# A change to a kernel

A Trainium2 kernel in raw Bass. Each change is traced through the code before it is run; then its result is given, and at the end why.

## The inputs

From the reference program:

~~~python
D_MODEL = 1024
BATCH = 1
SEQ = 256
DEPTH = 1
NSA_HEADS = 8
NSA_KV_GROUPS = 2
NSA_HPG = NSA_HEADS // NSA_KV_GROUPS
NSA_HEAD_DIM = 64
CMP_BLOCK = 32
CMP_STRIDE = 16
CMP_HIDDEN = 256
SLC_BLOCK = 64
SLC_COUNT = 16
WINDOW = 512
Q_BLOCK = 128
ROPE_THETA = 500000.0
ROPE_DIM = NSA_HEAD_DIM // 4
RET_HEADS = 4
RET_HEAD_DIM = 128
RET_CHUNK = 128
RET_ROT_BASE = 10000.0
MLP_HIDDEN = 4 * D_MODEL
NORM_EPS = 1e-6
NEG = -1e30
BIG = 1e30
NSA_Q_W = NSA_HEADS * NSA_HEAD_DIM
NSA_KV_W = NSA_KV_GROUPS * NSA_HEAD_DIM
RET_W = RET_HEADS * RET_HEAD_DIM
IN_SIZES = (NSA_Q_W, NSA_KV_W, NSA_KV_W, NSA_KV_W, NSA_KV_W, NSA_KV_W, NSA_KV_W, 3 * NSA_HEADS,
            RET_W, RET_W, RET_W, RET_W, D_MODEL, D_MODEL)
IN_WIDTH = sum(IN_SIZES)
MEM_LEN = 256
EPS = 1e-6
CHUNK = 64
SSD_D_INNER = D_MODEL
SSD_HEAD_DIM = 64
SSD_HEADS = SSD_D_INNER // SSD_HEAD_DIM
SSD_GROUPS = 2
SSD_STATE = 128
SSD_CONV = 4
SSD_CONV_CH = SSD_D_INNER + 2 * SSD_GROUPS * SSD_STATE
DT_MIN = 1e-3
def setup_inputs(seed=0):
    out = dict(first_inputs(seed))
    for name, value in second_inputs(seed + 1).items():
        if name != "x":
            out[name + "_2"] = value
    return out
def setup_inputs(seed=0):
    import zlib
    import numpy as np
    out = dict(_drawn_inputs(seed))
    spreads = {}
    factors = {'norm_mix': 2.808,
     'cmp_pos_k': 8.0,
     'cmp_pos_v': 2.811,
     'norm_mix_2': 2.838,
     'ssd_conv_b_2': 4.543,
     'ssd_norm_2': 5.445,
     'gla_b_a_2': 8.0,
     'gla_norm_2': 8.0,
     'norm_xattn_2': 8.0,
     'norm_mem_2': 8.0,
     'norm_ffn_2': 12.1,
     'norm_final_2': 8.011,
     'ssd_D_2': 8.0}
    for name, (base, spread) in spreads.items():
        noise = np.random.default_rng([zlib.crc32(name.encode()), seed]).standard_normal(out[name].shape)
        drawn = base * np.exp(spread * noise) if base else spread * noise
        out[name] = __import__('jax').numpy.asarray(drawn.astype(out[name].dtype))
    for name, factor in factors.items():
        out[name] = (out[name] * factor).astype(out[name].dtype)
    return out
~~~

## The kernel

This version passes the check below. Parts that the changes do not touch are left out, as marked.

~~~python
import math
from collections import deque, namedtuple
from contextlib import ExitStack
import numpy as np
import concourse.bass as bass
import concourse.mybir as mybir
F32 = mybir.dt.float32
F32R = mybir.dt.float32r
I32 = mybir.dt.int32
ALU = mybir.AluOpType
ACT = mybir.ActivationFunctionType
AX = mybir.AxisListType
P = 128
D = 1024
EPS = 1e-6
NEG = -1e30
RAW = 4
PARTS = 5
TILE = 1024
ROOM = 28100
NEVER = 1 << 30
# ... lines 22 to 26 left out
SEMS = (
    "x00", "x01", "x10", "x11", "gain", "ident", "consts", "decay", "cols", "rows", "pos", "w1k", "w1v", "w2k", "w2v", "wa2", "mem", "out",
    "pe", "hi", "lo",
    "act_step", "dve_step", "pool_step",
# ... lines 31 to 37 stand in the diff
    "px_max", "px", "mk_hi", "mk_lo", "mv_hi", "qx_hi", "pxT_hi", "ox_hi", "last_row", "before", "last_sum", "out_act", "out_rows",
)
Group = namedtuple("Group", "bank at use")
class Tile:
    def __init__(self, i, srcs, k, n, raw, h, l):
# ... lines 43 to 49 stand in the diff
    for name, n in sizes.items():
        out[name] = (at, n)
        at += n
    return out, at
# ... lines 54 to 57 left out
def chunks(v, n):
    return v.rearrange("p (c n) -> p c n", c=n)
class Room:
    def __init__(self, tensor, at):
        self.tensor, self.at = tensor, at
# ... lines 63 to 66 left out
def build(nc, a, out):
    with ExitStack() as ctx:
        def sbuf(name, shape, dt=F32):
            return ctx.enter_context(nc.sbuf_tensor(name, shape, dt))
        raws, parts = sbuf("raws", [P, RAW, TILE]), sbuf("parts", [P, PARTS, 2, TILE], F32R)
        consts, cols = sbuf("consts", [P, offsets(CONSTS)[1]]), sbuf("cols", [P, offsets(COLS)[1]])
        rows, posi = sbuf("rows", [P, offsets(ROWS)[1]]), sbuf("posi", [P, 2], I32)
        x, big = sbuf("x", [P, 2, D]), sbuf("big", [P, 2, D])
        w2k, w2v, wa2 = sbuf("w2k", [P, 2, 2, 64]), sbuf("w2v", [P, 2, 64]), sbuf("wa2", [80, 512])
        ident_, junk, half, ssq = sbuf("ident", [P, P]), sbuf("junk", [P, D]), sbuf("half", [P, 16]), sbuf("ssq", [P, 256])
# ... lines 77 to 81 left out
        room_r = sbuf("room_r", [P, ROOM], F32R)
        psum = ctx.enter_context(nc.psum_tensor("ps", [P, 8, 512], F32))
        s = {n: ctx.enter_context(nc.semaphore("s_" + n)) for n in SEMS}
        landed = [ctx.enter_context(nc.semaphore(f"s_landed{i}")) for i in range(RAW)]
        taken = [ctx.enter_context(nc.semaphore(f"s_taken{b}")) for b in range(8)]
# ... lines 87 to 92 left out
        upper, after = const("upper"), const("after")
        def f32(at, n):
            return room[:, at:at + n]
        def pair(at, c):
            return [room_r[:, at + i * 256 * c:at + (i + 1) * 256 * c].rearrange("p (c n) -> p c n", c=c)
# ... lines 98 to 108 left out
        sums = [[[stat(1) for _ in range(2)] for _ in range(2)] for _ in sq_of]
# ... lines 110 to 124 left out
        half_of = lambda g: slice(64 * g, 64 * g + 64)
# ... lines 126 to 139 left out
        k_parts = [room_r[:, at_sig1 + i:at_sig1 + i + 512].rearrange("p (b n) -> p b n", b=2) for i in (3072, 3584)]
# ... lines 141 to 158 left out
        w1v = f32(4096, 4096).rearrange("p (j n) -> p j n", j=16)
        rqT, rkT = (chunks(r1.take(1024), 4) for _ in range(2))
        RS = chunks(rqk_all[:, 0:1536], 4)
        decay = chunks(const("decay"), 4)
# ... lines 163 to 173 stand in the diff
        craw = chunks(r2.take(3108), 12)
        cv = chunks(r2.take(3072), 12)
        cw = col("conv_w").rearrange("p (c k) -> p c k", k=4)
# ... lines 177 to 183 left out
        cs, sel = room_r[:, 8448:8704], room_r[:, 8704:8720]
# ... lines 185 to 223 left out
        mv = [room_r[:, i:i + 2048].rearrange("p (t n) -> p t n", t=2) for i in (at_sig, 14336)]
        qx = chunks(room_r[:, at_sig + 2048:at_sig + 4096], 8)
        qx_rest = [chunks(room_r[:, i:i + 512], 2) for i in (at_a1, at_a1 + 512, at_sig + 4096, at_sig + 4608)]
        px = f32(12288, 2048).rearrange("p (t h n) -> p t h n", t=2, h=4)
        pxT = [room_r[:, i:i + 2048].rearrange("p (h m n) -> p h m n", h=4, m=2) for i in (0, 2048)]
        oxT = pair(4096, 8)
        xm, xden = stat(8), stat(8)
        mixT = [pair(8192, 8), pair(12288, 8)]
        gain_of = {u: gain2 if u == MIX2 else col(norm_gain[u]) for u in norm_gain}
# ... lines 233 to 239 stand in the diff
            count, uses, fifo, seen = 0, [0] * 8, deque(range(8)), {}
            def need(sem, n):
                if seen.get(id(sem), 0) < n:
                    seen[id(sem)] = n
                    e.wait_ge(sem, n)
# ... lines 245 to 261 left out
            def done(inst):
                nonlocal count
                count += 1
                inst.then_inc(s["pe"], 1)
                return count
            def ends(inst, name, b):
                where[name] = Group(b, done(inst), uses[b])
                fifo.append(b)
            def weight(src, k, n, paired=False):
                i, slot = len(tiles), len(loaded) % RAW
                raw = raws[:, slot, 0:k * n].rearrange("p (k n) -> p k n", k=k)
                h, l = (parts[:, i % PARTS, j, 0:k * n].rearrange("p (k n) -> p k n", k=k) for j in range(2))
                if paired:
                    srcs = [(raw[64 * g:64 * g + 64], src[64 * k * g:64 * k * (g + 1), :].rearrange("(k p) n -> p k n", p=64))
                            for g in range(2)]
                else:
                    srcs = [(raw, src.rearrange("(k p) n -> p k n", p=P))]
                t = Tile(i, srcs, k, n, raw, h, l)
                t.slot, t.before = slot, loaded[-RAW] if len(loaded) >= RAW else None
# ... lines 281 to 286 stand in the diff
                h, l = (parts[:, i % PARTS, j, 0:TILE].rearrange("p (k n) -> p k n", k=4) for j in range(2))
                t = Tile(i, [], 4, 256, chunks(w_sums[len(made) % 2], 4), h, l)
                t.sums, of.sums = of, t
                of.raw, of.h, of.l = (v.rearrange("p k (f n) -> p (k f) n", f=2)[:, 1:4, :] for v in (of.raw, of.h, of.l))
                tiles.append(t)
                made.append(t)
                t.nth_sums = len(made)
                return t
            def group(ps, pairs):
                for i, (l, r) in enumerate(pairs):
                    last = e.matmul(ps, l, r, start=i == 0, stop=i == len(pairs) - 1)
                return last
            def fm(name, w, c0, cn, hT, ready, first=0, paired=False):
                K = w.shape[0] // P
                for q0 in range(256 * first, cn, 256):
                    nb = min(256, cn - q0)
                    own = [weight(w[k0 * P:(k0 + 4) * P, c0 + q0:c0 + q0 + nb], 4, nb, paired) for k0 in range(0, K, 4)]
                    b = bank()
                    for c in range(0, nb, P):
                        ps = psum[:, b, 2 * c:2 * c + 256]
                        for k in range(K):
                            t = own[k // 4]
                            need(s["lo"], t.i + 1)
                            ready(k)
                            wh, wl = (v[:, k % 4, c:c + P] for v in (t.h, t.l))
                            e.matmul(ps, wh, hT[0][:, k, :], start=k == 0, stop=False)
                            e.matmul(ps, wh, hT[1][:, k, :], start=False, stop=False)
                            last = e.matmul(ps, wl, hT[0][:, k, :], start=False, stop=k == K - 1)
                            if c + P >= nb and k % 4 == 3 and k < K - 1:
                                t.release = done(last)
# ... lines 317 to 319 left out
                    own[-1].release = count
                    yield
            def tm(name, w, c0, cn, hT, ready, ahead=False, first=0, depths=None):
                K = w.shape[0] // P
                depths = depths or [2] * (K // 2)
                for b0 in range(512 * first, cn, 512):
                    nb = min(512, cn - b0)
                    own = [bank(), bank()]
                    tile_at = lambda k0, deep: weight(w[k0 * P:(k0 + deep) * P, c0 + b0:c0 + b0 + nb], deep, nb)
                    asked = None
                    k0 = 0
                    for deep, next_deep in zip(depths, depths[1:] + [0]):
                        w_ = asked or tile_at(k0, deep)
                        asked = None
                        need(s["lo"], w_.i + 1)
                        for t in range(2):
                            ps, tok = psum[:, own[t], 0:nb], slice(t * P, t * P + P)
                            for k in range(k0, k0 + deep):
                                ready(k, t)
                                wh, wl = w_.h[:, k - k0, :], w_.l[:, k - k0, :]
                                e.matmul(ps, hT[0][:, k, tok], wh, start=k == 0, stop=False)
                                e.matmul(ps, hT[0][:, k, tok], wl, start=False, stop=False)
                                last = e.matmul(ps, hT[1][:, k, tok], wh, start=False, stop=k == K - 1)
                            if not next_deep:
                                ends(last, (name, b0 // 512, t), own[t])
                        w_.release = done(last) if next_deep else count
                        k0 += deep
                        if ahead and next_deep:
                            asked = tile_at(k0, next_deep)
# ... lines 349 to 396 left out
            def lead(first, hT, ready):
                own = [bank() for _ in first]
                for k0 in (0, 4):
                    for (name, q, w, c0), b in zip(first, own):
                        w_ = weight(w[k0 * P:(k0 + 4) * P, c0 + 256 * q:c0 + 256 * q + 256], 4, 256)
                        need(s["lo"], w_.i + 1)
                        for c in (0, P):
                            ps = psum[:, b, 2 * c:2 * c + 256]
                            for k in range(k0, k0 + 4):
                                ready(k)
                                wh, wl = (v[:, k % 4, c:c + P] for v in (w_.h, w_.l))
                                e.matmul(ps, wh, hT[0][:, k, :], start=k + c == 0, stop=False)
                                e.matmul(ps, wh, hT[1][:, k, :], start=False, stop=False)
                                last = e.matmul(ps, wl, hT[0][:, k, :], start=False, stop=k == 7 and c == P)
                            if c and k0:
                                ends(last, (name, q), b)
                                w_.release = count
                            elif c:
                                w_.release = done(last)
# ... lines 416 to 514 left out
            def scores(p):
                t, i = divmod(p, 4)
                nk = P * (t + 1)
                need(s["qk"], 2)
# ... lines 519 to 553 left out
            def turn_r(name, src, t):
                need(s["r_rot"], 4 * t + 2 * (name == "rkT") + 2)
                turn((name, t), [src[:, t, h * P:h * P + P] for h in range(4)])
# ... lines 557 to 561 left out
            def ret_out(t):
                b = bank()
                out_of(*(("RS", h) for h in range(4)), ("rv", 0, 0), ("rv", 0, 1))
                for h in range(4):
                    pairs = [(RS[:, h, t * P:t * P + P], rv[:, 0, h * P:h * P + P])]
                    if t:
                        pairs.append((RS[:, h, 256:384], rv[:, 1, h * P:h * P + P]))
# ... lines 569 to 578 left out
            for p in range(8):
# ... lines 580 to 589 left out
                else:
                    where["pv", p] = Group(None, done(last), None)
# ... lines 592 to 606 left out
            run(fm(("first", 0), a["w_proj_a"][0], 0, D, nsaT, lambda k: out_of(("O", 0), ("O", 1)), paired=True),
                fm(("second", 0), a["w_proj_b"][0], 0, D, retT, lambda k: out_of(("retT", 0), ("retT", 1))))
            residual(MLP, "wo", tm("wo", a["w_out"][0], 0, D, mixT[0], mixed_ready(0)))
            def mlp(u, n, up, w_down):
                own = [bank() for _ in range(4)]
                sums_in = {}
                def product(ps, left, right, first=False, over=False):
                    for (lh, rh), begins, ends_ in (((0, 0), first, False), ((0, 1), False, False), ((1, 0), False, over)):
                        last = e.matmul(ps, left[lh], right[rh], start=begins, stop=ends_)
                    return last
                def down_by_sums(q):
                    first, over = q == by_sums[u][0], q == by_sums[u][-1]
                    if first:
                        sums_in.update({i: bank() for i in range(2)})
                    low, high = slice(0, 256), slice(256, 512)
                    c12, c11, c21 = psum[:, own[0], low], psum[:, own[0], high], psum[:, own[1], high]
                    p6, p5, p7, p1 = (psum[:, sums_in[i], c] for i in range(2) for c in (low, high))
                    w_ = weight(w_down[256 * q:256 * q + 256, 0:512], 2, 512)
                    sums = weight_sums(w_)
                    u11, u21, u12, u22 = ([v[:, k, t * P:t * P + P] for v in ups[q % 4]] for k in range(2) for t in range(2))
                    s3, s1, s2, s4 = ([v[:, i, :] for v in us[nth_sums[u][q] % 4]] for i in range(4))
                    w11, w22, w21 = ([v[:, i, :] for v in (w_.h, w_.l)] for i in range(3))
# ... lines 629 to 635 stand in the diff
                    product(p6, s2, t2, first)
                    last = product(p5, s1, t1, False, over)
                    if over:
                        ends(last, ("product", u, 0), sums_in[0])
# ... lines 640 to 657 stand in the diff
                            ends(last, (("down", u), h, t), own[2 * h + t])
# ... lines 659 to 670 stand in the diff
                                        own, n)
                down(n - 3, 1)
                if u == 0:
                    where["tail", MIX2] = Group(None, count, None)
# ... lines 675 to 679 left out
            def last_outputs(last_tiles, own, n):
                need(s["upT"], 16 + n)
                last_own = bank()
                for t, c, ps in ((0, slice(0, 512), psum[:, own[2], :]), (1, slice(0, 256), psum[:, own[3], 0:256]),
                                 (1, slice(256, 512), psum[:, last_own, 0:256])):
                    tok, alone = slice(t * P, t * P + P), c.start == 256
                    for q, w_ in last_tiles:
                        need(s["lo"], w_.i + 1)
                        for k in range(2):
                            wh, wl, (uh, ul) = w_.h[:, k, c], w_.l[:, k, c], ups[q % 4]
                            e.matmul(ps, uh[:, k, tok], wh, start=alone and q == n - 3 and k == 0, stop=False)
                            e.matmul(ps, uh[:, k, tok], wl, start=False, stop=False)
                            last = e.matmul(ps, ul[:, k, tok], wh, start=False, stop=q == n - 1 and k == 1)
# ... lines 693 to 696 left out
                for _, w_ in last_tiles:
                    w_.release = count
            wu = a["w_up"][0]
            after_residual(MLP, "wo", [("up", q, wu, 0) for q in range(2)])
            ups_of = fm("up", wu, 0, 4096, xT, x_ready(MLP), first=2)
# ... lines 702 to 704 left out
            mlp(0, 16, up_relu2, a["w_down"][0])
            w2 = a["w_in_2"][0]
            after_residual(MIX2, ("down", 0), [("cv", q, w2, 1024) for q in range(2)])
            convs = fm("cv", w2, 1024, 1536, xT, x_ready(MIX2), first=2)
# ... lines 709 to 711 left out
            fill = chain(tm("z", w2, 0, 1024, xT, x_ready(MIX2)), fm("gq", w2, 2576, 512, xT, x_ready(MIX2)),
                         fm("gk", w2, 3088, 512, xT, x_ready(MIX2)), tm("gv", w2, 3600, 1024, xT, x_ready(MIX2)),
                         tm("r", w2, 4624, 1024, xT, x_ready(MIX2)), fm("sig2", w2, 5664, 2048, xT, x_ready(MIX2)),
                         fm(("first", 1), a["w_up_ssd_2"][0], 0, D, yT, lambda k: need(s["yT"], 4)))
# ... lines 716 to 752 left out
            def diag(t, q):
# ... lines 754 to 763 left out
                if q % 2 == 0:
                    where["diag", t, q] = Group(None, done(last), None)
# ... lines 766 to 864 left out
            for h in range(4):
# ... lines 866 to 868 left out
                for t in range(2):
                    tok = slice(t * P, t * P + P)
# ... lines 871 to 908 left out
        def scalar(e):
# ... lines 910 to 916 left out
            def round_tile():
                nonlocal hi
                t = tiles[hi]
                if t.nth_sums:
                    e.wait_ge(s["w_sums"], t.nth_sums)
                else:
                    e.wait_ge(landed[t.slot], t.load)
                if gives_back(hi):
                    e.wait_ge(s["pe"], gives_back(hi))
                e.activation(t.h, t.raw, ACT.Copy).then_inc(s["hi"], 1)
# ... lines 927 to 953 left out
            def sum_of(v, t, q, u):
# ... lines 955 to 959 left out
                e.activation(junk[:, h:h + 512], v[:, t, 512 * q:512 * q + 512], ACT.Square, accum_out=sums[sq_of[u]][t][q],
                             scale=1 / 32).then_inc(s["sumsq"], 1)
            def rounds(u, q, eager=False, ts=(0, 1)):
                for t in ts:
# ... lines 964 to 967 left out
                    e.activation(dst_of[u][0][:, 4 * q:4 * q + 4, t * P:t * P + P],
                                 chunks(big[:, t, 512 * q:512 * q + 512], 4), ACT.Copy).then_inc(s["xT_hi"], 1)
            def mixed(u, sig):
                for q in range(4):
                    full((("second", u), q))
                    e.wait_ge(s["mix"], 4 * u + q + 1)
                    e.activation(mixT[u][0][:, 2 * q:2 * q + 2, :], sig[:, 8 + 2 * q:10 + 2 * q, :], ACT.Copy).then_inc(s["mix_hi"], 1)
# ... lines 975 to 1020 left out
            def qkv_out(blk):
                for t in range(2):
# ... lines 1023 to 1031 left out
                    copy_out(o, v, ("qkv", blk, t), scale=(MIX, t))
# ... lines 1033 to 1038 left out
            def tm_out(dst, name, blocks, u, f=ACT.Copy):
                for blk in range(blocks):
                    for t in range(2):
# ... lines 1042 to 1044 left out
                        e.activation(dst[:, t, 512 * blk:512 * blk + 512], psum[:, g.bank, :], f,
                                     scale=scaled(u, t)).then_inc(taken[g.bank], 1)
# ... lines 1047 to 1052 left out
            for i in range(2):
                full(("win", i))
                A, T = (halves(v) for v in (win_a[i], psum[:, where["win", i].bank, :]))
                step(e.activation(A[0:64, :, :], T[0:64, :, 0::2], ACT.Copy))
                step(e.activation(A[64:P, 0, :], T[64:P, 1, 1::2], ACT.Copy))
                emptied(e.activation(A[64:P, 1, :], T[64:P, 0, 1::2], ACT.Copy), ("win", i))
# ... lines 1059 to 1071 left out
            e.activation(q_parts[0], qT, ACT.Copy).then_inc(s["qk_hi"], 1)
            out_of("kT")
            e.activation(k_parts[0], kT, ACT.Copy).then_inc(s["qk_hi"], 1)
# ... lines 1075 to 1086 left out
            for g in range(2):
                r, c = half_of(g), slice(15 * g, 15 * g + 15)
                inst = e.activation(kTc[r, c], psum[r, where["kTc"].bank, c], ACT.Copy)
# ... lines 1090 to 1096 left out
            def scores(p):
# ... lines 1098 to 1104 left out
                for g in range(2):
                    S = halves(psum[:, where["S", p, g].bank, 0:2 * nk])
                    for br in range(2):
                        n = 2 * g + br
                        inst = e.activation(probs_of(p)[:, g, br, :], S[:, br, :], ACT.Exp, bias=nmax[:, p, n:n + 1],
                                            scale=0.125, accum_out=psums[:, p, n:n + 1])
# ... lines 1111 to 1121 left out
            emptied(e.activation(pcT[0:120, :], psum[0:120, where["cT"].bank, 0:256], ACT.Copy), "cT")
# ... lines 1123 to 1126 left out
            for p in range(8):
# ... lines 1128 to 1136 left out
                if p in (5, 7):
                    t = (p - 5) // 2
                    full(("retT", t))
                    e.activation(retT[0][:, :, t * P:t * P + P], chunks(psum[:, where["retT", t].bank, :], 4),
                                 ACT.Copy).then_inc(s["retT_hi"], 1)
                if p % 4 == 3:
                    t = p // 4
                    full(("O", t))
                    e.activation(nsaT[0][:, :, t * P:t * P + P], chunks(psum[:, where["O", t].bank, :], 4),
                                 ACT.Copy).then_inc(s["oT_hi"], 1)
# ... lines 1147 to 1154 left out
            def sums_rounded(u, q):
                if q in by_sums[u]:
                    n = nth_sums[u][q]
                    e.wait_ge(s["u_sums"], n + 1)
                    e.activation(us[n % 4][0], chunks(u_sums[n % 2], 4), ACT.Copy).then_inc(s["us_hi"], 1)
            def first_copied(u):
# ... lines 1161 to 1169 stand in the diff
                out_of(("up", q))
                e.activation(r, r, ACT.Square).then_inc(s["up"], 1)
                if q >= 4:
                    until(where["down", 0, q - 4].at)
# ... lines 1174 to 1181 stand in the diff
                for t in range(2):
                    e.wait_ge(s["z"], 2 * q + t + 1)
                    c = slice(512 * q, 512 * q + 512)
                    e.activation(z_squares[:, t, c], z[:, t, c], ACT.Square, accum_out=zsums[t][q], scale=1 / 32).then_inc(s["zsq"], 1)
# ... lines 1186 to 1189 left out
            def conv_in(q):
                full(("cv", q))
                out_of(("cv", q))
                for i in (2 * q, 2 * q + 1):
                    e.activation(cv[:, i, :], craw[:, i, 0:256], ACT.Identity, scale=cw[:, i, 0:1],
# ... lines 1195 to 1205 left out
            for t in range(2):
                e.wait_ge(s["zrstd"], t + 1)
                e.activation(x[:, t, :], z[:, t, :], ACT.Copy, scale=rstd[sq_of[MIX2]][t]).then_inc(s["y"], 1)
# ... lines 1209 to 1215 left out
            step(e.activation(a1T[0:16, :], psum[0:16, where["a1"].bank, 0:256], ACT.Copy))
            emptied(e.activation(a1T[64:80, :], psum[64:80, where["a1"].bank, 0:256], ACT.Copy), "a1")
# ... lines 1218 to 1230 left out
            step(e.activation(sums_, psum[:, where["dec"].bank, 0:32], ACT.Copy))
            e.wait_ge(s["pe"], where["cs"].at)
            e.activation(cs, psum[:, where["cs"].bank, 0:256], ACT.Copy).then_inc(s["cs_hi"], 1)
# ... lines 1234 to 1236 left out
            def seg(q):
# ... lines 1238 to 1240 left out
                for i in range(2):
                    full(("seg", q, i))
                    v = psum[:, where["seg", q, i].bank, :].rearrange("p (h t n) -> p h t n", h=2, t=2)
                    for t in range(2):
                        for h in range(2):
                            n = 4 * q + 2 * i + h
                            inst = e.activation(E(t, q)[:, 2 * i + h, :], v[:, h, t, :], ACT.Relu,
                                                bias=sums3[:, t, n:n + 1], scale=-1.0)
# ... lines 1249 to 1253 left out
                for t in range(2):
                    out_of(("seg", q, 1))
                    e.activation(E(t, q), E(t, q), ACT.Exp, scale=-1.0).then_inc(s["decays"], 1)
# ... lines 1257 to 1264 left out
            def y_out(t, g):
                full(("yT", t, g))
                e.wait_ge(s["yT_gain"], 2 * g + t + 1)
                e.activation(yT[0][:, 4 * g:4 * g + 4, t * P:t * P + P], chunks(xs[:, t, 512 * g:512 * g + 512], 4),
                             ACT.Copy).then_inc(s["yT_hi"], 1)
# ... lines 1270 to 1287 left out
            e.activation(tmpg, bcum, ACT.Exp, scale=1 / 16).then_inc(s["bexp"], 1)
            e.activation(kt_, bcum, ACT.Exp, scale=-1 / 16).then_inc(s["bexp"], 1)
            until(where["la", 1].at + 5)
            e.wait_ge(s["klast"], 1)
            e.activation(kh, kh, ACT.Exp, scale=1 / 16).then_inc(s["khexp"], 1)
            e.activation(dec.unsqueeze(2), bcum.rearrange("p h (c n) -> p (h c) n", c=4)[:, :, 63:64], ACT.Exp,
                         scale=1 / 16).then_inc(s["dec"], 1)
# ... lines 1295 to 1301 left out
            def o_T(j):
# ... lines 1303 to 1305 left out
                e.activation(oT[0][:, c0:c0 + 4, t * P:t * P + P], chunks(gr[:, t, 512 * (j % 2):512 * (j % 2) + 512], 4),
                             ACT.Copy).then_inc(s["oT2_hi"], 1)
# ... lines 1308 to 1323 left out
            def projections3():
                for q in range(4):
# ... lines 1326 to 1328 left out
                    e.activation(mkT[0][:, 2 * q:2 * q + 2, :], mk[:, 2 * q:2 * q + 2, :], ACT.Copy).then_inc(s["mk_hi"], 1)
                for blk in range(2):
                    for t in range(2):
# ... lines 1332 to 1334 left out
                        e.activation(mv[0][:, t, 512 * blk:512 * blk + 512], psum[:, g.bank, :], ACT.Copy,
                                     scale=scaled(MEM, t)).then_inc(s["mv_hi"], 1)
            put_behind(projections3())
            for q in range(4):
                full(("qx", q))
                e.activation(qx[:, 2 * q:2 * q + 2, :], halves(psum[:, where["qx", q].bank, :]), ACT.Copy).then_inc(s["qx_hi"], 1)
# ... lines 1341 to 1351 left out
            def px_T(h):
                full(("pxT", h))
                e.activation(pxT[0][:, h, :, :], halves(psum[:, where["pxT", h].bank, :]), ACT.Copy).then_inc(s["pxT_hi"], 1)
            px_T(0)
            px_T(1)
            for h in range(4):
# ... lines 1358 to 1360 left out
                e.activation(oxT[0][:, 2 * h:2 * h + 2, :], halves(psum[:, where["ox", h].bank, :]),
                             ACT.Copy).then_inc(s["ox_hi"], 1)
            residual("xo", FFN)
            until(where["spread", FFN].at)
            for q in range(11):
                until(where["gate", q].at)
                sums_rounded(1, q - 1)
# ... lines 1368 to 1374 left out
                e.activation(ups[q % 4][0], tmps[q % 4], ACT.Copy).then_inc(s["up_hi"], 1)
# ... lines 1376 to 1384 left out
            e.activation(junk[:, 512:768], x[:, 1, 512:768], ACT.Square, accum_out=sums[sq_of["final"]][1][1],
                         scale=1 / 32).then_inc(s["sumsq"], 1)
            e.wait_ge(s["rstd"], 2 * nth_rstd["final"] + 1)
            e.wait_ge(s["last_row"], 2)
            e.activation(x[:, 0, 0:512], big[:, 0, 0:512], ACT.Copy, scale=rstd[sq_of["final"]][0]).then_inc(s["out_act"], 1)
# ... lines 1390 to 1394 left out
            e.activation(x[:, 1, 0:512], big[:, 1, 0:512], ACT.Copy, scale=rstd[sq_of["final"]][1]).then_inc(s["out_act"], 1)
            e.wait_ge(s["out_act"], 2)
            e.dma_start(o[:, 1, 0:512], x[:, 1, 0:512]).then_inc(s["out"], 16)
            assert hi == len(tiles)
        block.scalar(scalar)
        def vector(e):
            lo, steps, behind, behind_at = 0, 0, iter(()), NEVER
# ... lines 1402 to 1407 left out
            def rest_of_tile():
                nonlocal lo
                t = tiles[lo]
                if t.sums and not t.nth_sums:
                    sums_of(t)
                e.wait_ge(s["hi"], lo + 1)
                e.tensor_tensor(t.l, t.raw, t.h.bitcast(F32), ALU.subtract).then_inc(s["lo"], 1)
                lo += 1
            def until(v):
                nonlocal behind_at
                while True:
                    tile_at = gives_back(lo) if lo < len(tiles) else NEVER
# ... lines 1420 to 1423 left out
                    else:
                        rest_of_tile()
# ... lines 1426 to 1445 left out
            def rest(src, dst, hi_sem, n, done_sem):
                e.wait_ge(s[hi_sem], n)
                tt(dst[1], src, dst[0].bitcast(F32), ALU.subtract).then_inc(s[done_sem], 1)
            def sums_of(t):
                raw, o = chunks(raws[:, t.slot, :], 4), t.sums.raw
                e.wait_ge(landed[t.slot], t.load)
                if t.sums.nth_sums > 2:
                    e.wait_ge(s["lo"], made[t.sums.nth_sums - 3].i + 1)
                step(e.tensor_tensor(o[:, 0:2, :], raw[:, 1:3, :], bc(raw[:, 0, :], 1, [P, 2, 256]), ALU.add))
                settle()
                step(e.tensor_tensor(o[:, 2, :], o[:, 0, :], raw[:, 2, :], ALU.add))
                settle()
                e.tensor_tensor(o[:, 3, :], o[:, 2, :], raw[:, 3, :], ALU.add).then_inc(s["w_sums"], 1)
            def sums_rest(u, q):
                if q in by_sums[u]:
                    n = nth_sums[u][q]
                    rest(chunks(u_sums[n % 2], 4), us[n % 4], "us_hi", n + 1, "usT")
            def join(u, factor):
                p6, p5, p7 = (psum[:, where["product", u, i].bank, c:c + 256] for i, c in ((0, 0), (0, 256), (1, 0)))
                first, w_, low, high = joined[:, 0, 256:512], joined[:, 0, 0:256], joined[:, 1, 0:256], joined[:, 1, 256:512]
                until(where["product", u, 1].at)
                e.wait_ge(s["first_product"], u + 1)
                step(tt(joint, p6, first, ALU.subtract))
                settle()
                emptied(tt(w_, joint, p5, ALU.subtract), ("product", u, 0))
                step(tt(high, p7, joint, ALU.subtract))
                out_of(("product", u, 0))
                emptied(tt(low, w_, p7, ALU.subtract), ("product", u, 1))
                stt(x[:, 0, 0:512], joined[:, 0, :], factor[0], x[:, 0, 0:512], ALU.mult, ALU.add).then_inc(s["joined"], 1)
                settle()
                out_of(("product", u, 1))
                stt(x[:, 1, 0:512], joined[:, 1, :], factor[1], x[:, 1, 0:512], ALU.mult, ALU.add).then_inc(s["joined"], 1)
                e.wait_ge(s["joined"], 2 * u + 2)
# ... lines 1479 to 1487 left out
                    e.wait_ge(s["pe"], where[name].at)
                    emptied(tt(block_of(t, q), chunks(bank_of(name), 4), bc(gain_of[u][:, 4 * q:4 * q + 4], 2, [P, 4, P]),
                               ALU.mult), name)
# ... lines 1491 to 1496 stand in the diff
                    c = slice(512 * q, 512 * q + 512)
                    e.wait_ge(s["pe"], where[name, q, t].at)
                    if factor is None:
# ... lines 1500 to 1503 left out
                    emptied(inst, (name, q, t))
                for t in range(2):
                    if not late:
# ... lines 1507 to 1525 stand in the diff
                    e.wait_ge(s["rows"], 80)
                    for q in range(2):
                        for t in range(2):
                            c = slice(512 * q, 512 * q + 512)
# ... lines 1530 to 1543 left out
            def gated(u, sig):
                for q in range(4):
                    name = ("first", u), q
# ... lines 1547 to 1551 left out
            def mixed(u, sig):
                until(where[("first", u), 3].at + 1)
# ... lines 1554 to 1565 left out
            rest_of_tile()
            rests(MIX, 0, (1,))
            rest_of_tile()
            rest_of_tile()
            gains(MIX, 1, True)
            rest_of_tile()
# ... lines 1572 to 1636 left out
            def rotations():
                yield where["hid", 1].at
                rotate_r("rq", rq, 0)
                rest(qT, q_parts, "qk_hi", 1, "qk")
                rest(kT, k_parts, "qk_hi", 2, "qk")
# ... lines 1642 to 1651 left out
            for i, pe_col in enumerate(("pe_k", "pe_v")):
                until(where["win", i].at)
                out_of(("win", i))
                A = win_a[i]
                src = bass.AP(A.tensor, A.offset, [list(A.ap[0]), [1, 16], [128, 2], [8, 15]])
                tt(win_b[i][:, 0:480].rearrange("p (j g c) -> p j g c", j=16, g=2), src,
# ... lines 1658 to 1760 left out
                    emptied(tt(l_, chunks(bank_of(("O", t)), 4), h_.bitcast(F32), ALU.subtract), ("O", t))
            mixed(0, sig1)
            residual("wo", MLP)
# ... lines 1764 to 1773 stand in the diff
            residual(("down", 0), MIX2, mlp_rstd, "mlp_rstd")
            spread(MIX2)
            into_craw = fm_out(craw[:, :, 3:259], "cv", 6)
# ... lines 1777 to 1837 left out
            for t in range(2):
# ... lines 1839 to 1842 left out
                if t == 0:
                    rows_ = slice(32, 48)
# ... lines 1845 to 1867 left out
            def y_part(t, g):
                c = slice(512 * g, 512 * g + 512)
# ... lines 1870 to 1997 left out
            def projections3():
# ... lines 1999 to 2005 left out
                for blk in range(2):
                    for t in range(2):
                        g, c = where["mv", blk, t], slice(512 * blk, 512 * blk + 512)
# ... lines 2009 to 2048 left out
            for q in range(11):
                r, name = tmps[q % 4], ("gate", q)
                until(where[name].at)
                sums_rest(1, q - 1)
# ... lines 2053 to 2061 left out
            def add(q, t):
                full((name, q, t))
                c = slice(512 * q, 512 * q + 512)
# ... lines 2065 to 2073 left out
            part, rest_ = x[:, 1, 512:768], x[:, 1, 768:D]
            e.wait_ge(s["rstd"], 2 * nth_rstd["final"] + 1)
            out_of((name, 1, 0))
            stt(x[:, 0, 512:D], x[:, 0, 512:D], rstd[sq_of["final"]][0], gain[:, 512:D], ALU.mult, ALU.mult).then_inc(s["out_rows"], 1)
# ... lines 2078 to 2082 left out
            e.wait_ge(s["before"], 1)
            e.tensor_tensor_reduce(junk[:, 768:D], rest_, rest_, 1 / D, last_sums[2], ALU.mult, ALU.add, sum_D).then_inc(s["last_sum"], 1)
# ... lines 2085 to 2087 left out
            stt(rest_, rest_, rstd[sq_of["final"]][1], gain[:, 768:D], ALU.mult, ALU.mult).then_inc(s["out_rows"], 1)
            assert lo == len(tiles)
        block.vector(vector)
        def gpsimd(e):
# ... lines 2092 to 2101 left out
            def normed(after_, order):
                for t in range(2):
                    s0, s1 = sums[sq_of[after_]][t]
# ... lines 2105 to 2112 left out
            def up_sums_of(u, q):
                n = nth_sums[u][q]
                v, o = tmps[q % 4].rearrange("p k (t n) -> p (k t) n", t=2), chunks(u_sums[n % 2], 4)
                if n >= 2:
                    e.wait_ge(s["usT"], n - 1)
                step(e.tensor_tensor(o[:, 0:2, :], v[:, 0:4:3, :], bc(v[:, 1, :], 1, [P, 2, P]), ALU.subtract))
                settle()
# ... lines 2120 to 2127 stand in the diff
                        e.wait_ge(s["up"], q + 1)
                    up_sums_of(u, q)
            def rsqrt_mean(o, ss, n, sem):
                step(e.tensor_scalar(o, ss, 1.0 / n, EPS, ALU.mult, ALU.add))
# ... lines 2132 to 2144 left out
            for i in range(2):
                c = slice(256 * i, 256 * i + 256)
# ... lines 2147 to 2155 left out
                e.dma_start(row(name), v.partition_broadcast(P)).then_inc(s["rows"], 16)
            normed(MLP, (3, 4))
            for t in range(2):
                r = rstd[sq_of[MLP]][t]
# ... lines 2160 to 2165 stand in the diff
                            a["w_in_2"][0][:, c0:c0 + 16].rearrange("(k p) n -> p k n", p=P)).then_inc(s["narrow"], 16)
            e.memset(craw[:, :, 0:3], 0.0).then_inc(s["pad"], 1)
            for t in range(2):
                s0, s1 = sums[sq_of[MIX2]][t]
# ... lines 2170 to 2214 left out
            of, n = sums[sq_of["final"]], 4 * sq_of["final"]
# ... lines 2216 to 2226 left out
            e.tensor_tensor(before_D, of[1][1], before_1, ALU.add).then_inc(s["before"], 1)
# ... lines 2228 to 2230 left out
        def sync(e):
            xin = a["x"].rearrange("b (t p) d -> p (b t) d", p=P)
            e.dma_start(ident, a["ident"]).then_inc(s["ident"], 16)
            e.dma_start(x[:, 1, 0:512], xin[:, 1, 0:512]).then_inc(s["x10"], 16)
# ... lines 2235 to 2241 stand in the diff
                    e.dma_start(to, v).then_inc(landed[t.slot], 16)
                if t.i == 2:
                    for half_ in range(2):
# ... lines 2245 to 2251 left out
            for t, n in ((0, 1), (1, 3)):
                e.wait_ge(s["out_rows"], n)
                e.dma_start(o[:, t, 512:D], x[:, t, 512:D]).then_inc(s["out"], 16)
            e.wait_ge(s["out"], 64)
        block.sync(sync)
def shape_constants():
# ... lines 2258 to 2263 left out
    tok = i[:, None] + P * np.arange(2)[None, :]
    v["cmask"] = np.where(end[None, None, :] <= tok[:, :, None], 0.0, NEG).reshape(P, 30)
    v["crow"] = tok >= 31
# ... lines 2267 to 2284 left out
WEIGHTS = ["x", "w_in", "cmp_k_w1", "cmp_k_w2", "cmp_v_w1", "cmp_v_w2", "w_proj_a", "w_proj_b", "w_out", "w_up",
           "w_down", "norm_final", "mem_2", "w_in_2", "ssd_dt_bias_2", "ssd_A_log_2", "ssd_D_2", "gla_w_a2_2",
           "w_up_ssd_2", "w_up_gla_2", "w_o_2", "w_xq_2", "w_xkv_2", "w_xo_2", "w_ffn_in_2", "w_ffn_out_2",
           "norm_final_2"]
def kernel(**inputs):
# ... lines 2290 to 2309 left out
    out = nc.dram_tensor("out_0", (1, 256, D), F32, kind="ExternalOutput").ap()
# ... lines 2311 to 2313 left out
~~~

## The check

Each version is built for the chip and then run in the instruction-level simulator with its race detector on. The run must end, and the outputs must be finite and agree with the reference within bounds. A version can fail by a data race, a semaphore race, a deadlock, NaN or inf, wrong values, a read of memory that it has not written, or a refusal by the build. The simulator fills memory that was never written with NaN and refuses most reads of bytes that still belong to an earlier tile.

## Change 1, to the kernel above

~~~diff
--- before.py
+++ after.py
@@ -31,7 +31,7 @@
     "final_col", "gain2", "sumsq", "zsq", "rstd", "z", "zrstd", "mlp_rstd", "x_scale", "spread", "xT_hi", "xT", "y",
     "zeros", "red", "trig", "q_rot", "r_rot", "gsig", "again", "no_keys", "win_end", "windows", "pc_sub", "pc_exp", "pc", "nmax", "weighed",
     "ret_sq", "ret_rstd", "ret", "oT_hi", "retT_hi", "gates", "mix", "mix_hi", "mixT", "up", "up_hi", "upT",
-    "qk_hi", "qk", "w_sums", "u_sums", "us_hi", "usT", "first_product", "joined",
+    "qk_hi", "qk", "w_sums", "u_sums", "us_hi", "usT", "first_product", "joined", "sent_hi", "sent_minus", "sent_lo",
     "pad", "conv_in", "conv", "silu", "gated", "Aexp", "dt", "soft_e", "soft_exp", "soft_sq", "soft", "a", "a_twice", "narrow", "sel", "cs_hi", "decays", "X", "Xd", "E",
     "y_sq", "y_sum", "y_rstd", "y_out", "yT_gain", "yT_hi", "yT", "la", "la_min", "la_ln", "bcum", "bexp", "qt", "kt",
     "klast", "khexp", "kh", "dec", "e2", "r", "o_sum", "o_rstd", "o_out", "oT2_hi", "oT2",
@@ -43,7 +43,7 @@
         self.i, self.srcs, self.k, self.n = i, srcs, k, n
         self.raw, self.h, self.l = raw, h, l
         self.slot = self.load = self.before = None
-        self.sums = self.nth_sums = None
+        self.sums = self.nth_sums = self.nth_sent = None
         self.release = None
 def offsets(sizes):
     at, out = 0, {}
@@ -163,11 +163,12 @@
         rss, rrs = stat(8), stat(8)
         ups = [pair(4096 + 1024 * i, 2) for i in range(4)]
         tmps = [chunks(f32(8192 + 512 * i, 512), 2) for i in range(4)]
-        by_sums = [range(1, 14), range(1, 10)]
+        by_sums = [range(15), range(1, 10)]
         nth_sums = [{q: i for i, q in enumerate(by_sums[0])}, {q: i + len(by_sums[0]) for i, q in enumerate(by_sums[1])}]
         w_sums = [f32(14592 + 1024 * i, 1024) for i in range(2)]
         u_sums = [f32(16640 + 512 * i, 512) for i in range(2)]
         us = [[chunks(v[:, :, :].rearrange("p c n -> p (c n)"), 4) for v in pair(17664 + 1024 * i, 2)] for i in range(4)]
+        at_sent = (10240, 12288, 24576)
         joint = f32(21760, 256)
         joined = f32(22272, 1024).rearrange("p (t n) -> p t n", t=2)
         r2 = Room(room, 8192)
@@ -233,7 +234,7 @@
         dst_of = {MIX: xT, MLP: xT, MIX2: xT, MEM: memT, XATTN: xT, FFN: xT}
         BLOCKS = [(t, q) for q in range(2) for t in range(2)]
         where = {}
-        tiles, loaded, made = [], [], []
+        tiles, loaded, made, sent = [], [], [], []
         def gives_back(i):
             return tiles[i - PARTS].release if i >= PARTS else 0
         def tensor(e):
@@ -281,6 +282,17 @@
                 t.load = 16 * len(srcs) + (t.before.load if t.before else 0)
                 tiles.append(t)
                 loaded.append(t)
+                return t
+            def weight_sent(src):
+                slot, at = len(loaded) % RAW, at_sent[len(sent) % 3]
+                raw = chunks(raws[:, slot, :], 2)
+                h, l = (chunks(room_r[:, i:i + 1024], 2) for i in (at, at + 1024))
+                t = Tile(None, [(raw, src.rearrange("(k p) n -> p k n", p=P))], 2, 512, raw, h, l)
+                t.slot, t.before = slot, loaded[-RAW]
+                t.load = 16 + t.before.load
+                sent.append(t)
+                loaded.append(t)
+                t.nth_sent = len(sent)
                 return t
             def weight_sums(of):
                 i = len(tiles)
@@ -629,7 +641,7 @@
                     t1, t3, t2, t4 = ([v[:, i, :] for v in (sums.h, sums.l)] for i in range(4))
                     need(s["lo"], w_.i + 1)
                     product(p1, u11, w11, first)
-                    product(c11, u12, w21)
+                    product(c11, u12, w21, first and q == 0)
                     need(s["usT"], nth_sums[u][q] + 1)
                     w_.release = done(product(c12, s4, w22))
                     need(s["lo"], sums.i + 1)
@@ -640,18 +652,26 @@
                     last = product(p7, s3, t3, False, over)
                     if over:
                         ends(last, ("product", u, 1), sums_in[1])
-                    sums.release = done(product(c21, u22, t4))
+                    sums.release = done(product(c21, u22, t4, first and q == 0))
                 def down(q, h):
                     need(s["upT"], (16 if u else 0) + q + 1)
                     if h == 0 and q in by_sums[u]:
                         return down_by_sums(q)
-                    w_ = weight(w_down[256 * q:256 * q + 256, 512 * h:512 * h + 512], 2, 512)
-                    need(s["lo"], w_.i + 1)
+                    if h and q in asked:
+                        w_ = asked[q]
+                        need(s["sent_lo"], 16 * w_.nth_sent)
+                    else:
+                        w_ = weight(w_down[256 * q:256 * q + 256, 512 * h:512 * h + 512], 2, 512)
+                        need(s["lo"], w_.i + 1)
                     for t in range(2):
                         ps, tok = psum[:, own[2 * h + t], :], slice(t * P, t * P + P)
                         for k in range(2):
                             wh, wl, (uh, ul) = w_.h[:, k, :], w_.l[:, k, :], ups[q % 4]
-                            e.matmul(ps, uh[:, k, tok], wh, start=q == 0 and k == 0, stop=False)
+                            if h == 0 and t and k == 0 and q == by_sums[u][-1] + 1 and 0 in by_sums[u]:
+                                for c in (slice(0, 256), slice(256, 512)):
+                                    e.matmul(ps[:, c], uh[:, k, tok], wh[:, c], start=False, stop=False)
+                            else:
+                                e.matmul(ps, uh[:, k, tok], wh, start=q == 0 and k == 0, stop=False)
                             e.matmul(ps, uh[:, k, tok], wl, start=False, stop=False)
                             last = e.matmul(ps, ul[:, k, tok], wh, start=False, stop=q == n - 1 and k == 1)
                         if q == n - 1:
@@ -659,12 +679,20 @@
                     w_.release = count if q == n - 1 else done(last)
                     if h:
                         where["down", u, q] = Group(None, count, None)
+                asked = {}
+                def ask(q):
+                    if u == 0:
+                        asked[q] = weight_sent(w_down[256 * q:256 * q + 256, 512:D])
                 for q in range(2, n):
+                    if q > 2:
+                        ask(q - 2)
                     up(q)
                     down(q - 2, 0)
                     if q < n - 1:
                         down(q - 2, 1)
+                ask(n - 2)
                 down(n - 2, 0)
+                ask(n - 1)
                 down(n - 1, 0)
                 if u:
                     return last_outputs([(q, weight(w_down[256 * q:256 * q + 256, 512:D], 2, 512)) for q in range(n - 3, n)],
@@ -1161,9 +1189,20 @@
                 full(("product", u, 1))
                 e.activation(joined[:, 0, 256:512], psum[:, where["product", u, 1].bank, 256:512],
                              ACT.Copy).then_inc(s["first_product"], 1)
+            def sent_rounded(n):
+                t = sent[n]
+                e.wait_ge(landed[t.slot], t.load)
+                if n >= 3:
+                    e.wait_ge(s["pe"], sent[n - 3].release)
+                e.activation(t.h, t.raw, ACT.Copy).then_inc(s["sent_hi"], 1)
+                e.wait_ge(s["sent_hi"], n + 1)
+                e.activation(t.l, t.h.bitcast(F32), ACT.Copy, scale=-1.0).then_inc(s["sent_minus"], 1)
             def up(q):
                 until(where["up", q].at)
-                sums_rounded(0, q - 1)
+                if q > 2:
+                    sums_rounded(0, q - 1)
+                if q > 1:
+                    sent_rounded(q - 2)
                 full(("up", q))
                 r = tmps[q % 4]
                 emptied(e.activation(r, halves(psum[:, where["up", q].bank, :]), ACT.Relu), ("up", q))
@@ -1174,8 +1213,11 @@
                     e.wait_ge(s["pe"], where["down", 0, q - 4].at)
                 e.wait_ge(s["up"], q + 1)
                 e.activation(ups[q % 4][0], r, ACT.Copy).then_inc(s["up_hi"], 1)
+                if q in (1, 2):
+                    sums_rounded(0, q - 1)
             for q in range(16):
                 up(q)
+            sent_rounded(14)
             first_copied(0)
             residual(("down", 0), MIX2)
             for q in range(2):
@@ -1491,6 +1533,9 @@
             def rests(u, q, ts=(0, 1)):
                 for t in ts:
                     rest(block_of(t, q), place(dst_of[u], 4 * q, t), "xT_hi", 4 * u + 2 * q + t + 1, "xT")
+            def due_rest(u):
+                if gives_back(lo) < where["tail", u].at:
+                    rest_of_tile()
             def residual(name, u, factor=None, factor_in=None, n=0):
                 late = u == MIX2
                 def add(q, t):
@@ -1507,19 +1552,19 @@
                         until(where[name, 0, t].at)
                     add(0, t)
                 if late:
-                    rest_of_tile()
+                    due_rest(u)
                 gains(u, 0, late)
                 if late:
-                    rest_of_tile()
+                    due_rest(u)
                 rests(u, 0)
                 if late:
-                    rest_of_tile()
+                    due_rest(u)
                 for t in range(2):
                     if not late:
                         until(where["tail", u].at if u != "final" else where[name, 1, t].at)
                     add(1, t)
                 if late:
-                    rest_of_tile()
+                    due_rest(u)
                 gains(u, 1, True)
                 rests(u, 1)
                 if u == MIX2:
@@ -1764,10 +1809,13 @@
             for q in range(16):
                 r, name = tmps[q % 4], ("up", q)
                 until(where[name].at)
-                sums_rest(0, q - 1)
+                if q > 2:
+                    sums_rest(0, q - 1)
                 full(name)
                 e.wait_ge(s["up"], q + 1)
                 rest(r, ups[q % 4], "up_hi", q + 1, "upT")
+                if q in (1, 2):
+                    sums_rest(0, q - 1)
             e.wait_ge(s["gain2"], 1)
             e.wait_ge(s["mlp_rstd"], 2)
             join(0, [mlp_rstd[:, t:t + 1] for t in range(2)])
@@ -2120,8 +2168,14 @@
                 step(e.tensor_tensor(o[:, 2, :], o[:, 1, :], v[:, 0, :], ALU.add))
                 settle()
                 e.tensor_tensor(o[:, 3, :], v[:, 2, :], o[:, 2, :], ALU.subtract).then_inc(s["u_sums"], 1)
+            def send(n):
+                t = sent[n]
+                e.wait_ge(s["sent_minus"], n + 1)
+                e.dma_start(t.l, t.srcs[0][1].bitcast(F32R), accum_op=ALU.add).then_inc(s["sent_lo"], 16)
             def all_up_sums(u):
                 for q in by_sums[u]:
+                    if u == 0 and q > 1:
+                        send(q - 2)
                     if u:
                         e.wait_ge(taken[where["prod", q].bank], where["prod", q].use)
                     else:
@@ -2160,6 +2214,8 @@
                 e.wait_ge(s["rstd"], 2 * nth_rstd[MLP] + t + 1)
                 e.tensor_tensor(mlp_rstd[:, t:t + 1], r, r, ALU.mult).then_inc(s["mlp_rstd"], 1)
             all_up_sums(0)
+            for n in (13, 14):
+                send(n)
             e.wait_ge(s["xT"], 4 * MIX2 + 4)
             for i, c0 in enumerate((5648, 2560)):
                 e.dma_start(narrow[:, :, 16 * i:16 * i + 16],
@@ -2235,7 +2291,10 @@
             w1_behind = {7: 0, 9: 1, 11: 2, 12: 3, 17: 4, 18: 5, 19: 6, 21: 7}
             for t in loaded:
                 if t.before:
-                    e.wait_ge(s["lo"], t.before.i + 1)
+                    if t.before.nth_sent:
+                        e.wait_ge(s["sent_hi"], t.before.nth_sent)
+                    else:
+                        e.wait_ge(s["lo"], t.before.i + 1)
                     if t.before.sums:
                         e.wait_ge(s["w_sums"], t.before.sums.nth_sums)
                 for to, v in t.srcs:
~~~

### Trace

1. The diff, in order.
- `SEMS` gains `sent_hi`, `sent_minus`, `sent_lo`. `Tile` gains `nth_sent`.
- `by_sums[0]` goes from 1..13 to 0..14. `at_sent` names three 2048-column places in the room, at 10240, 12288 and 24576.
- `weight_sent` makes a tile with a raw slot but no place in `parts` or `tiles`.
- `down_by_sums` gets start flags at q=0 for `c11` and `c21`. `down` takes sent tiles for h=1 and splits one matmul at q=15. `ask` is added.
- ACT gets `sent_rounded` and earlier `sums_rounded`; DVE gets the matching `sums_rest`.
- `residual` makes its four tile steps conditional through `due_rest`.
- Pool gets `send`, an accumulating DMA that raises `sent_lo`. Sync waits on `sent_hi` when a slot's previous tile was sent.

2. Does the missing normal q=0 leave banks without a start? At q=0, `c11` (own[0] columns 256:512) starts, which by the Trainium skill's PSUM page clears the bits of the whole bank. `c12` follows without start into clear bits and overwrites. `c21` (own[1] high) starts. Own[1] low is not written until q=15. There `0 in by_sums[u]`, t=1 and k=0 select two matmuls: low overwrites, high accumulates. The next matmul adds over the full bank. At u=1, `first and q == 0` is never true because its sums begin at q=1, and normal q=0 starts those banks. The flags hold.

3. Which tiles are sent? q=3 asks for weight block 1, q=4 for 2, up to q=15 for 13, then 14 and 15. That makes 15 sent tiles, sent[n] being block n+1. Block 0 at h=1 takes the ordinary path. ACT rounds sent[0] in `up(2)` through sent[13] in `up(15)`, then sent[14]. Pool sends 0..12 inside the loop for q=2..14, then 13 and 14. All counts are 15.

4. Can the raw slots deadlock? Loads run u2a, u2b, d00, d01, sent0, u3a, u3b, d10, sent1. Sent0's predecessor is u2a, whose `lo` precedes up 2. Sent1's predecessor is sent0, waiting `sent_hi` 1, raised in ACT `up(2)`. In the middle, sent[5] waits `sent_hi` 5, from `up(6)`, before `up(7)` needs it; d60, loaded ahead of it, is no obstacle. At the end, sent13 follows sent12; sent14 follows u15b. The next lead's first tile waits `sent_hi` 14 and its third 15, both raised before `first_copied`. No cycle appears.

5. Does Pool hold ACT in a loop? Pool at q=2 waits `sent_minus` 1, done at the start of ACT `up(2)`. ACT's end of `up(2)` needs `u_sums` 2, already produced at Pool q=1. At q=14 Pool waits `sent_minus` 13 from `up(14)`, and `up(15)` needs `u_sums` 15 afterwards. This moves forward. PE `down(0,0)` needs `usT` 1, produced in the tails of ACT and DVE `up(1)`.

6. Are `tmps`, `us` and `u_sums` overwritten early? ACT `up(4)` first waits `u_sums` 4, so Pool has read tmps[0]. Pool's fourth sum waited `usT` 2, after DVE's rest of q=0. `us` reuse at n=4 occurs in `up(5)`, after `up(4)` waited for `down` 0. `u_sums` reuse waits `usT`. Closed.

7. Does `due_rest` skip a needed tile? With the sent tiles out of `tiles`, the order ends d13, s13, d14, s14, d15, M0..M3, next. Give-backs for M0..M3 and one more are releases of d13, s13, d14, s14, d15, all before the tail. The following one depends on M0's release, past the tail, so it is skipped and left to a later `until`. The condition fits this.

8. Who writes the sent parts? ACT writes `t.h`, waits `sent_hi` n+1, then writes `t.l = -h`. For n>=3 it first waits for sent[n-3].release, so the same place modulo 3 is free; PE had waited for that tile's DMA. Raw is not read after `sent_hi`, so the slot may reload. The accumulate is issued from Pool, where the Trainium skill's DMA page permits accumulation; source and destination are both float32r. The place at 10240 meets `mixT[0]` before (done with wo), and 10240:14336 meets `craw`/`cv` after; the `craw` write follows the tail. The earlier tenant of 24576 is in left-out lines.

9. Can PE's wait on `sent_lo` be met by the wrong DMA? Pool runs `e.dma_start(t.l, ..., accum_op=ALU.add).then_inc(s["sent_lo"], 16)` on one semaphore for every tile. PE runs `need(s["sent_lo"], 16 * w_.nth_sent)`. For sent[0] the wait is 16, in `down(1, 1)`, after up 3. Send(1) waits only for `sent_minus` 2, raised in ACT `up(3)` by `sent_rounded(1)`, which stands before `full(("up", 3))`. It needs neither PE's `down(1,1)` nor completion of send(0). Pool between the two waits `up` 3 and computes sums; it never waits `sent_lo`.

10. Does the n>=3 wait close it? Middle trip: send(6) needs `sent_rounded(6)` in `up(8)`, which waits for sent[3].release. That proves `sent_lo` 64, while send(5) counts toward 96. Sends 4 and 5 may still be running, yet PE's waits for 80 and 96 are open. At the end send(13) and send(14) likewise have no completion wait between them. So two or three DMAs share the counter on every trip.

11. Does the Pool queue order them? The Trainium skill's DMA page says a DMA's increments come from up to 16 engines finishing independently, that DMAs across engines are not ordered, and that two in flight on one semaphore let a wait pass with fill from the later one. PE's wait for 16 can be reached by 15 increments of send(0) and one of send(1), leaving part of `t.l` at -h. The raw loads avoid this with `landed` per slot; three sent places have only one semaphore.

12. Weighing: PSUM starts, tile order, slot recycling and the Pool/ACT/PE chain close. The fault followed to its end is the shared `sent_lo`, unordered from sent[0] and sent[1] on, whatever the schedule. A refusal of the accumulating float32r DMA and the hidden tenant at 24576 are lesser risks. The expected report is a semaphore race on `sent_lo`; a pass would need the simulator to treat Pool's DMA completions as ordered.

Verdict before the run: it fails with a semaphore race (chance of passing: 35 in 100).

### Result

The version failed with a semaphore race.

~~~text
SemaphoreRace: Pool (I-11427) increments semaphore 174:s_sent_lo from 16 to 32 and is not ordered after PE (I-1856)'s wait for it >= 16, which can be met by Pool (I-11418) (incremented it to 16) and also by this update: on hardware the wait may pass after either.
~~~

## Trying a fix

Steps 9 to 11 found it: the message's first number, 32, is send(1)'s total on `sent_lo`, and its 16 is PE's wait for sent[0]. Each `send` must issue only after every earlier increment landed. A Pool wait in `send` supplies that for all fifteen, without further semaphores.

~~~diff
--- before.py
+++ after.py
@@ -2172,4 +2172,6 @@
                 t = sent[n]
                 e.wait_ge(s["sent_minus"], n + 1)
+                if n:
+                    e.wait_ge(s["sent_lo"], 16 * n)
                 e.dma_start(t.l, t.srcs[0][1].bitcast(F32R), accum_op=ALU.add).then_inc(s["sent_lo"], 16)
             def all_up_sums(u):
~~~

Before send(n) issues, Pool sees 16 * n, so the later increment is ordered after all increments that PE's wait for sent[n-1] counts. That is safe even when PE waits late. The DMA awaited is already issued and needs nothing more from PE, so no cycle arises. The count still ends at 240. Remaining risks are a hidden tenant of 24576 and later data races or values that the early stop concealed. Chance of passing: 77 in 100.

The patched version passed the check.

The pass confirms that the counter was the fault. The patch cures it and gives up overlap between successive `send` DMAs. "the message's first number, 32" is wrong: 32 ends "from 16 to 32". "must issue only after" is too strong: one counter per place, as `landed` has per slot, would also serve, ordered by the release wait.

## Why change 1 failed

The rule quoted in step 11 decides it: with two DMAs in flight on one semaphore, engine completions of the later can fill the earlier one's count. Before the change, this path waited with `need(s["lo"], w_.i + 1)`, raised by DVE instructions. On a chip, PE could read `t.l` while part of it still holds -h. That is harm by the same rule; no chip run is shown.

The trace in hindsight. Step 9 decided it; step 10 showed that the release wait reaches back only three sends, and step 11 gave the chip's rule. Step 1 says that ACT gets an earlier `sums_rounded`, which is false: at q=2 the call moves from the start of `up` to its end, and at q=1, where the old call did nothing, the new one also stands at the end. One detail of step 4 is false: d60 is not loaded ahead of sent[5]. At q=8 `ask(6)` makes sent[5] before `down(6, 0)` makes d60, so the `down` tile made before sent[5] is d50; the slot order still closes. Before `send(6)` the release wait proves `sent_lo` 64 and by itself leaves the waits of 80 and 96 unproved. Whether ACT's `until` in `up(8)` already puts PE past the wait of 80, as step 10 denies, depends on left-out lines; the wait of 96 in `down(6, 1)` comes after up 8 either way. Step 8 left the earlier tenant of 24576 to left-out lines. That doubt and the feared refusal of the float32r accumulate stand unchanged in the patched version, so neither fails this check; so do the start flags, `due_rest` and slot order of steps 2, 4 and 7.

To carry over. When a change adds a stream of DMAs with several destination places but one completion semaphore, check that each later DMA's issue is ordered after the consumer's wait for the earlier one, or after the increments which that wait counts; a reuse guard n places back protects the counter by itself only if there is one semaphore per place.
